# A change to a kernel

A Trainium2 kernel in raw Bass for eight cores. Each change is traced through the code before it is run; then its result is given, and at the end why.

## The inputs

From the reference program:

~~~python
D_MODEL = 1024
BATCH = 16
SEQ = 2048
DEPTH = 2
HEAD_DIM = 64
ROPE_THETA = 10000.0
BLOCK = 128
NORM_EPS = 1e-6
NEG_INF = -1e30
DA_HEADS = D_MODEL // (2 * HEAD_DIM)
DA_QK = DA_HEADS * 2 * HEAD_DIM
DA_V = DA_HEADS * 2 * HEAD_DIM
WINDOW = 128
SW_HEADS = D_MODEL // HEAD_DIM
SW_KV_HEADS = 4
SW_GROUP = SW_HEADS // SW_KV_HEADS
FFN_HIDDEN = ((8 * D_MODEL // 3 + 255) // 256) * 256
N_A = DEPTH // 2
N_B = DEPTH - N_A
def setup_inputs(seed: int = 0) -> dict:
    key = jax.random.key(seed)
    ks = jax.random.split(key, 24)
    f32 = jnp.float32
    def w(k, shape, fan_in):
        return jax.random.normal(k, shape, f32) * (fan_in ** -0.5)
    def gain(k, shape):
        return 1.0 + 0.02 * jax.random.normal(k, shape, f32)
    x = jax.random.normal(ks[0], (BATCH, SEQ, D_MODEL), f32)
    offset = jax.random.randint(ks[1], (BATCH, 1), 0, 4096, dtype=jnp.int32)
    positions = jnp.arange(SEQ, dtype=jnp.int32)[None, :] + offset
    return {
        'x': x,
        'positions': positions,
        'attn_norm': gain(ks[2], (DEPTH, D_MODEL)),
        'ffn_norm': gain(ks[3], (DEPTH, D_MODEL)),
        'w_gate_up': w(ks[4], (DEPTH, D_MODEL, 2 * FFN_HIDDEN), D_MODEL),
        'w_down': w(ks[5], (DEPTH, FFN_HIDDEN, D_MODEL), FFN_HIDDEN),
        'da_w_qkv': w(ks[6], (N_A, D_MODEL, 2 * DA_QK + DA_V), D_MODEL),
        'da_q_norm': gain(ks[7], (N_A, 2, HEAD_DIM)),
        'da_k_norm': gain(ks[8], (N_A, 2, HEAD_DIM)),
        'da_lambda': 0.1 * jax.random.normal(ks[9], (N_A, 4, HEAD_DIM), f32),
        'da_subln': gain(ks[10], (N_A, 2 * HEAD_DIM)),
        'da_w_o': w(ks[11], (N_A, DA_V, D_MODEL), DA_V),
        'kv_norm': gain(ks[12], (D_MODEL,)),
        'w_kv': w(ks[13], (D_MODEL, 2 * SW_KV_HEADS * HEAD_DIM), D_MODEL),
        'k_norm': gain(ks[14], (HEAD_DIM,)),
        'sw_w_q': w(ks[15], (N_B, D_MODEL, SW_HEADS * HEAD_DIM), D_MODEL),
        'sw_q_norm': gain(ks[16], (N_B, HEAD_DIM)),
        'sw_sinks': 0.5 * jax.random.normal(ks[17], (N_B, SW_HEADS), f32),
        'sw_w_o': w(ks[18], (N_B, SW_HEADS * HEAD_DIM, D_MODEL), SW_HEADS * HEAD_DIM),
    }
~~~

## The kernel

This version passes the check below. Parts that the changes do not touch are left out, as marked.

~~~python
import math
from contextlib import ExitStack
import numpy as np
import concourse.bass as bass
import concourse.mybir as mybir
from concourse.bass_utils import run_bass_kernel_spmd
F32 = mybir.dt.float32
BF16 = mybir.dt.bfloat16
I32 = mybir.dt.int32
ALU = mybir.AluOpType
AF = mybir.ActivationFunctionType
AX = mybir.AxisListType
D = 1024
S_LEN = 2048
NSEQ = 2
T = 512
NST = 4
NMT = S_LEN // T
NT = NSEQ * NMT
HID = 2816
NHC = 22
NDN = 11
EPS = 1e-6
NRING = 5
NX = 12
NSTG = 4
LAMBDA_INIT = 0.8 - 0.6 * math.exp(-0.3 * 0)
P_AN0, P_AN1, P_FN0, P_FN1, P_KVN = 0, 8, 16, 24, 32
P_QN0, P_KN0, P_SUB, P_KN1, P_QN1 = 40, 41, 42, 43, 44
P_SINK = 45
P_LAM = 61
P_INVF = 61 + 256
NPC = P_INVF + 1
C_ID, C_MCUR, C_MPREV, C_BONES, C_OMEAN, C_RPERM = 0, 128, 256, 384, 512, 640
NCC = 768
SLABS = ["qk%d" % n for n in range(8)] + ["v0_%d_%d" % (hf, q) for hf in range(2) for q in range(2)]
# ... lines 37 to 39 left out
NSLAB = len(SLABS)
SLAB_ID = {s: i for i, s in enumerate(SLABS)}
def layers(s):
    return s < NT, s >= 1
def job_order(s):
    l0, l1 = layers(s)
    a = [(0, j) for j in range(16 if s == 0 else 8)] if l0 else []
    b = [(1, j) for j in range(10)] if l1 else []
    if l0 and l1:
        out = a[:4] + b[:5] + a[4:5] + b[5:8] + a[5:6] + b[8:] + a[6:]
    else:
        out = a + b
    return out, [(2, j) for j in range(8, 16)] if s + 1 < NT else []
NZ = [len(job_order(s)[0]) for s in range(NT + 1)]
JOBS = [job_order(s)[0] + job_order(s)[1] for s in range(NT + 1)]
JB = [sum(len(j) for j in JOBS[:s]) for s in range(NT + 2)]
def job_tile(s, k):
    return s + (0, -1, 1)[JOBS[s][k][0]]
def raw_banks():
    bank, before, held = [], [], {}
    for s in range(NT + 1):
        for k in range(len(JOBS[s])):
            n = JB[s] + k
            b = (0, 1, 2, 4)[n % 4] if k < NZ[s] else n % 2
            bank.append(b)
            before.append(held.get(b))
            held[b] = n
    return bank, before
RAW, RAW_BEFORE = raw_banks()
def n_values(s):
    l0, l1 = layers(s)
    return (4 if l1 else 0) + (8 if l0 else 0)
VB = [sum(n_values(q) for q in range(s)) for s in range(NT + 2)]
def swa_units(mt):
    units = []
    for st in range(NST):
        blks = [(st * 128, st, C_MPREV)] if 4 * mt + st > 0 else []
        blks.append((128 + st * 128, st + 1, C_MCUR))
        for g in range(2):
            for bi, blk in enumerate(blks):
                units.append((st, g, bi == 0, bi == len(blks) - 1) + blk)
    return units
def att_steps(u):
    return [(h, j) for h in range(8) for j in range(4 * (u % NMT) + 4)]
def prob_bases():
    bw, ba, n = [], [], 0
    for s in range(NT + 1):
        l0, l1 = layers(s)
        bw.append(n)
        n += len(swa_units((s - 1) % NMT)) if l1 else 0
        ba.append(n)
        n += len(att_steps(s)) if l0 else 0
    return bw, ba
PBW, PBA = prob_bases()
def norm_order():
    order = [(0, 0)]
    for s in range(NT + 1):
        l0, l1 = layers(s)
        order += [(3, s - 1)] if l1 else []
        if l0:
            order += [(1, s)] + ([(0, s + 1)] if s + 1 < NT else []) + [(2, s)]
    return {k: i for i, k in enumerate(order)}
def mask_counts():
    out, n = [], 0
    for s in range(NT + 1):
        l0, l1 = layers(s)
        for _ in swa_units((s - 1) % NMT) if l1 else []:
            n += 1
            out.append((n, True))
        for h, j in att_steps(s) if l0 else []:
            diag = j >= 4 * (s % NMT)
            n += int(diag)
            out.append((n, diag))
    return out
MASKED = mask_counts()
NORD = norm_order()
COST = {"raw": 0.87, "bon": 0.22, "rot": 0.22, "sS": 0.22, "sAV": 0.54, "S": 0.22, "AV": 0.54, "t1": 0.35, "t0": 0.35, "ss": 0.22,
        "wo1": 0.87, "g1": 0.87, "u1": 0.87, "wo0": 1.73, "dn1": 2.4, "dn0": 2.4, "nm": 0.7, "g0": 1.73, "u0": 1.73}
def cost(it):
    if it[0] == "gap":
        return it[1]
    if it[0] == "vv":
        return 0.87
    return COST.get(it[0], 0.0)
def weave(a, b):
    ta, tb = sum(map(cost, a)) or 1.0, sum(map(cost, b)) or 1.0
    out, i, j, ca, cb = [], 0, 0, 0.0, 0.0
    while i < len(a) or j < len(b):
        if j == len(b) or (i < len(a) and ca / ta <= cb / tb):
            ca += cost(a[i])
            out.append(a[i])
            i += 1
        else:
            cb += cost(b[j])
            out.append(b[j])
            j += 1
    return [it for it in out if it[0] != "gap"]
def norm_items(k, done_with_sums):
    return done_with_sums + [("rst", k)] + [("nm", k, c) for c in range(8)]
def z_items(s):
    l0, l1 = layers(s)
    n = NZ[s]
    vals = ([("vv", 0, st, 0) for st in range(NST)] if l1 else []) + ([("vv", 1, v, hf) for v in range(8) for hf in range(2)] if l0 else [])
    out = []
    chunks = [("nm", 2, c) for c in range(8)]
    if l1 and not l0:
        out += [("ss", 2, 7), ("rst", 2)] + chunks
    for k in range(n + 3):
        if k < n:
            out.append(("raw", k, 0))
        if 0 <= k - 1 < n:
            out.append(("bon", k - 1))
        if k < n:
            out.append(("raw", k, 1))
        if l0 and l1:
            if k == 0:
                out += [("ss", 2, 7), ("rst", 2)]
            if 1 <= k < 4:
                out += chunks[3 * k - 3:3 * k]
        if k >= n and vals:
            out.append(vals.pop(0))
        if 0 <= k - 3 < n:
            out.append(("rot", k - 3))
        if k >= n and vals:
            out.append(vals.pop(0))
    units = []
    if l1:
        nu = len(swa_units((s - 1) % NMT))
        for k in range(nu + 2):
            if k < nu:
                units.append(("sS", k))
            if 0 <= k - 1 < nu:
                units.append(("smk", k - 1))
            if k >= 2:
                units.append(("sAV", k - 2))
    return out + weave(units, vals) + ([("halo",)] if l1 else [])
def x_items(s):
    l0, l1 = layers(s)
    att, dense, up = [], [], []
    if l0:
        steps = att_steps(s)
        for k in range(len(steps) + 2):
            if k < len(steps):
                att.append(("S", k))
            if 0 <= k - 1 < len(steps) and steps[k - 1][1] >= 4 * (s % NMT):
                att.append(("mk", k - 1))
            if k >= 2:
                h, j = steps[k - 2]
                if j == 0 and h > 0:
                    att.append(("gap", 0.8))
                att.append(("AV", k - 2))
                if j == 1 and h % 2 == 0 and h > 0:
                    att.append(("tail", h // 2 - 1))
    if l1:
        dense += [("gap", 1.0)] + [("t1", st) for st in range(NST)]
        for o in range(8):
            dense.append(("wo1", o, 0))
            if o > 0:
                dense.append(("ss", 3, o - 1))
            dense += [("wo1", o, 1), ("sq", 3, o)]
        dense += norm_items(3, [("gap", 1.0), ("ss", 3, 7), ("gap", 2.0)])
        for i in range(NHC):
            up += [("g1", i, 0), ("g1", i, 1), ("u1", i, 0), ("u1", i, 1)]
    return weave(att, dense + up)
def y_items(s):
    l0, l1 = layers(s)
    nxt = s + 1 < NT
    a, b = [], []
    if l1:
        for o in range(8):
            b += [("dn1", o, 0), ("dn1", o, 1), ("xo", o)]
            if o < 4 and l0:
                b.append(("xr", 4 + o))
    if l0:
        if not l1:
            a += [("xr", 4 + o) for o in range(4)]
        a += [("gap", 6.0), ("tail", 3), ("gap", 5.0)] + [("t0", st) for st in range(NST)] + [("gap", 1.0)]
        for o in range(8):
            a.append(("wo0", o))
            if o > 0:
                a.append(("ss", 1, o - 1))
            a.append(("sq", 1, o))
        a += [("gap", 1.0)] + norm_items(1, [("ss", 1, 7)]) + [("gap", 1.0)]
        if nxt:
            a[a.index(("t0", 3)) + 1:a.index(("t0", 3)) + 1] = [("pos",)] + [("xs", c) for c in range(4)]
    out = weave(a, b)
    if not l0:
        return out
    early = []
    for i in range(NHC):
        early.append(("g0", i))
        if nxt:
            if i == 0:
                early += [("xl", c) for c in range(4)]
            if i < 6:
                early += [("tab", 3 * i + q) for q in range(3)]
            if 3 <= i < 7:
                early += [("sq", 0, 2 * (i - 3)), ("sq", 0, 2 * (i - 3) + 1)]
        early.append(("u0", i))
        if nxt:
            if 3 <= i < 7:
                early += [("ss", 0, 2 * (i - 3)), ("ss", 0, 2 * (i - 3) + 1)]
            if i == 6:
                early.append(("rst", 0))
            if 7 <= i < 11:
                early += [("nm", 0, 2 * (i - 7)), ("nm", 0, 2 * (i - 7) + 1)]
        if i == 10:
            out += early
            early = []
    late = early
    for o in range(8):
        late.append(("dn0", o, 0))
        if o > 0:
            late.append(("ss", 2, o - 1))
        late += [("dn0", o, 1), ("sq", 2, o)]
    keys = []
    for k in range(NZ[s], len(JOBS[s])):
        keys += [("raw", k, 0), ("raw", k, 1), ("gap", 1.5), ("bon", k), ("gap", 1.5), ("rot", k), ("gap", 1.5)]
    return out + weave(keys, late)
PROLOGUE = [("xl", c) for c in range(4)] + [("xs", c) for c in range(4)] + [("pos",)] + [("tab", k) for k in range(18)]
for _c in range(8):
    PROLOGUE += [("sq", 0, _c), ("ss", 0, _c)]
PROLOGUE += [("cast", 0), ("cast", 1), ("rst", 0)] + [("nm", 0, c) for c in range(8)] + [("cast", n) for n in range(2, NRING)]
ITEMS = [z_items(s) + x_items(s) + y_items(s) for s in range(NT + 1)]
def item_slabs(s, it):
    kind = it[0]
    if kind == "raw":
        l, j = JOBS[s][it[1]]
        if l == 1:
            return [(s, "k1" if j < 2 else "q1_%d" % ((j - 2) // 2))]
        return [(s + l // 2, "qk%d" % (j // 2))]
    if kind == "vv":
        return [(s, "v1" if it[1] == 0 else "v0_%d_%d" % (it[2] // 4, it[3]))]
    if kind in ("wo0", "wo1"):
        return [(s, "%s_%d" % (kind, it[1] // 2))]
    if kind in ("g0", "u0", "g1", "u1"):
        return [(s, "gu%s_%d" % (kind[1], it[1]))]
    if kind in ("dn0", "dn1"):
        b = it[1] * NHC + it[2] * 11
        return [(s, "%s_%d" % (kind, k)) for k in range(b // 16, (b + 10) // 16 + 1)]
    return []
def load_order():
    order = []
    for s in range(NT + 1):
        for it in ITEMS[s]:
            order += [k for k in item_slabs(s, it) if k not in order[-400:]]
    return order
LOADS = load_order()
LOAD_ID = {k: n for n, k in enumerate(LOADS)}
CASTS = [name for s, name in LOADS if s == (0 if name in SLABS[:SLAB_ID["k1"]] else 1)]
CAST_ID = {name: m for m, name in enumerate(CASTS)}
FIRST_L1 = SLAB_ID["k1"]
def is_cast(n):
    s, name = LOADS[n]
    return s == (0 if SLAB_ID[name] < FIRST_L1 else 1)
def cast_places():
    last = {}
    for s in range(2):
        for i, it in enumerate(ITEMS[s]):
            for k in item_slabs(s, it):
                last[LOAD_ID[k]] = (s, i)
    places, at = {}, (0, 0)
    for n in range(NRING, len(LOADS)):
        if is_cast(n):
            at = max(at, last[n - NRING])
            places.setdefault(at, []).append(n)
    return places
CAST_AT = cast_places()
SLAB_GAIN = {"k1": P_KVN, "v1": P_KVN}
SLAB_GAIN.update(("q1_%d" % n, P_AN1) for n in range(4))
def build_program():
    nc = bass.Bass("TRN2", target_bir_lowering=False)
    es = ExitStack()
    dr = {}
    dr["x"] = nc.dram_tensor("x", [NT, 128, 8, T], F32, kind="ExternalInput").ap()
    dr["pos"] = nc.dram_tensor("pos", [NSEQ, S_LEN], I32, kind="ExternalInput").ap()
    dr["w"] = nc.dram_tensor("w", [NSLAB, 128, 2048], F32, kind="ExternalInput").ap()
    dr["params"] = nc.dram_tensor("params", [128, NPC], F32, kind="ExternalInput").ap()
    dr["consts"] = nc.dram_tensor("consts", [128, NCC], F32, kind="ExternalInput").ap()
    out_d = nc.dram_tensor("out", [NT, 128, 8, T], F32, kind="ExternalOutput").ap()
    wscr = nc.dram_tensor("wscr", [NSLAB, 128, 2048], BF16).ap()
    def sb(name, shape, dt):
        return es.enter_context(nc.sbuf_tensor(name, shape, dt))
    def sem(name):
        return es.enter_context(nc.semaphore(name))
    KT0 = sb("KT0", [128, 8, S_LEN], BF16)
    V0 = sb("V0", [128, 16, 8, 130], BF16)
    xb = sb("xb", [128, NX, T], F32)
    hA = sb("hA", [128, 8, T], BF16)
    hB = sb("hB", [128, 8, T], BF16)
    hC = sb("hC", [128, 8, T], BF16)
    ob = sb("ob", [128, NST, D], BF16)
    hid = sb("hid", [128, NHC, T], BF16)
    K1T = sb("K1T", [128, 2, 640], BF16)
    V1 = sb("V1", [128, 5, 4, 66], BF16)
    ring = [sb("ring%d" % i, [128, 2048], BF16) for i in range(NRING)]
    PT = [sb("PT%d" % i, [128, 1024], BF16) for i in range(3)]
# ... lines 337 to 342 left out
    rj = [sb("rj", [128, T], F32), gate[1]]
    t1 = [sb("t1_%d" % i, [128, T], F32) for i in range(2)]
    t2 = [sb("t2_%d" % i, [128, T], F32) for i in range(2)]
    stage = ob[:].rearrange("p a b -> p (a b)").bitcast(F32).rearrange("p (c n) -> p c n", c=4)
    et = t1[0][:].rearrange("p (s e) -> p s e", s=4)
    eo = [b[:].rearrange("p (s e) -> p s e", s=4) for b in (t1[1], t2[0], t2[1])]
    sqn = [sb("sqn%d" % i, [128, T], BF16) for i in range(2)]
# ... lines 350 to 361 left out
    ps = es.enter_context(nc.psum_tensor("ps", [128, 8 * 512], F32))
    lamw = rn[:, 0:128].rearrange("p (a d) -> p a d", a=2)
    q1T = hid[:, 0:8, :]
# ... lines 365 to 374 left out
    p_ss, p_raw, p_bon, p_rot, p_v, p_sc, p_av = sem("p_ss"), sem("p_raw"), sem("p_bon"), sem("p_rot"), sem("p_v"), sem("p_sc"), sem("p_av")
# ... lines 376 to 382 left out
    a_v, a_p, a_oln, a_ors, a_par, a_cw = sem("a_v"), sem("a_p"), sem("a_oln"), sem("a_ors"), sem("a_par"), sem("a_cw")
# ... lines 384 to 393 left out
    def bank(b, c0=0, n=512):
        return ps[:, b * 512 + c0: b * 512 + c0 + n]
    def cc(off, n=128):
        return cbf[:, off:off + n]
    def slab_view(n, stride):
        return ring[n % NRING][:].rearrange("p (kc n) -> p kc n", n=stride)
    def xc(t, c):
        return xb[:, (8 * t + c) % NX, :]
    def x_loads(t, c):
        return sum(1 for q in range(t + 1) for k in range(8) if (8 * q + k) % NX == (8 * t + c) % NX)
    def x_ready(t, c):
        return x_in[(8 * t + c) % NX], 16 * x_loads(t, c)
    def x_free(t, c):
        n = x_loads(t, c) - 1
        return (x_out[(8 * t + c) % NX], 16 * n) if n else None
# ... lines 409 to 418 left out
        l1 = s >= 1
# ... lines 420 to 441 left out
    def rot_bank(s, k):
        return 5 + (JB[s] + k) % 2 if k < NZ[s] else 2
    def rope_done(n):
        return (d_rope, (n + 1) // 2), (g_rope, n // 2)
    def rope_row(s, k):
        l, j = JOBS[s][k]
        if l == 1:
            return K1T[:, j, 128:640] if j < 2 else q1T[:, j - 2, :]
        tok0 = (job_tile(s, k) % NMT) * T
        return hC[:, j, :] if j < 8 else KT0[:, j - 8, tok0:tok0 + T]
    def halo_count(t):
        return 2 * (t - t // NMT)
    def pe_program(pe):
        arrived = set()
        def weights(s, name):
            n = LOAD_ID[(s, name)]
            if n not in arrived:
                arrived.add(n)
                if is_cast(n):
                    pe.wait_ge(a_cw, CAST_ID[name] + 1)
                    pe.wait_ge(d_cw, CAST_ID[name] + 1)
                else:
                    pe.wait_ge(ring_in[n % NRING], in_value[n])
            return n
        def project(s, name, colo, act, b, kcs=range(8), h_in=None):
            sv = slab_view(weights(s, name), 256)
            for kc in kcs:
                if h_in:
                    pe.wait_ge(h_in[0], h_in[1] + kc + 1)
                mm = pe.matmul(bank(b), lhsT=sv[:, kc, colo:colo + 128], rhs=act[:, kc, :], start=(kc == 0), stop=(kc == 7))
            return mm
        def stats(t, k, c):
            n = 8 * NORD[(k, t)] + c
            pe.wait_ge(a_sq, n + 1)
            b = {0: 2, 1: 4, 2: 7, 3: 7}[k]
            pe.matmul(bank(b), lhsT=cc(C_OMEAN), rhs=sqn[n % 2][:], start=(c == 0), stop=(c == 7)).then_inc(p_ss, 1)
        def raw(s, k, half):
            n = JB[s] + k
            l, j = JOBS[s][k]
# ... lines 481 to 498 left out
            else:
                mm = project(s, "q1_%d" % ((j - 2) // 2), (j % 2) * 128, hB, b, kcs)
            if half:
                mm.then_inc(p_raw, 1)
        def bones(s, k):
            n = JB[s] + k
            pe.wait_ge(a_qsq, n + 1)
            if n >= 1:
                pe.wait_ge(a_qln, n)
            pe.matmul(bank(3), lhsT=cc(C_BONES), rhs=sqj[n % 2][:], start=True, stop=True).then_inc(p_bon, 1)
        def rotate(s, k):
            n = JB[s] + k
# ... lines 511 to 515 left out
            elif n >= 2:
                pe.wait_ge(d_t2, n - 1)
                if k < 2 and b == 5 and s > 0:
                    pe.wait_ge(d_res[0], 16 * s)
            pe.matmul(bank(b), lhsT=cc(C_RPERM), rhs=qnb[n % 3][:], start=True, stop=True).then_inc(p_rot, 1)
        def values(s, l0, i, half):
            v = i + (4 if l0 and s >= 1 else 0)
            b = (7, 0, 1)[v % 3]
            if half == 0:
                if v >= 3:
                    pe.wait_ge(a_v, VB[s] + v - 2)
                elif v > 0:
                    last = max(n for n in range(JB[s], JB[s] + NZ[s]) if RAW[n] == b)
                    pe.wait_ge(d_qn, last + 1)
            if l0:
                sv = slab_view(weights(s, "v0_%d_%d" % (i // 4, half)), 512)
                st = i % 4
                for kc in range(4):
                    mm = pe.matmul(bank(b), lhsT=hA[:, 4 * half + kc, st * 128:(st + 1) * 128], rhs=sv[:, kc, :],
                                   start=(half == 0 and kc == 0), stop=(half == 1 and kc == 3))
                if half:
                    mm.then_inc(p_v, 1)
            else:
                sv = slab_view(weights(s, "v1"), 256)
                for kc in range(8):
                    mm = pe.matmul(bank(b, 0, 256), lhsT=hB[:, kc, i * 128:(i + 1) * 128], rhs=sv[:, kc, 0:256],
                                   start=(kc == 0), stop=(kc == 7))
                mm.then_inc(p_v, 1)
        def window_scores(s, ui):
            step = PBW[s] + ui
            st, g, first, last, kc0, vblk, moff = swa_units((s - 1) % NMT)[ui]
            if ui == 0:
                for w in rope_done(JB[s] + max(JOBS[s].index((1, j)) for j in range(10)) + 1):
                    pe.wait_ge(*w)
                pe.wait_ge(d_t2, JB[s] + NZ[s])
                if (s - 1) % NMT > 0:
                    pe.wait_ge(g_halo, halo_count(s - 1))
            pe.wait_ge(a_p, step)
            sa = bank(5).rearrange("p (a b) -> p a b", a=4)
            sc = bank(6).rearrange("p (a b) -> p a b", a=4)
            pe.matmul(sa, lhsT=K1T[0:64, g, kc0:kc0 + 128], rhs=q1T[0:64, 4 * g:4 * g + 4, st * 128:(st + 1) * 128], start=True, stop=True)
            pe.matmul(sc, lhsT=K1T[64:128, g, kc0:kc0 + 128], rhs=q1T[64:128, 4 * g:4 * g + 4, st * 128:(st + 1) * 128],
                      start=True, stop=True, tile_position=(64, 0)).then_inc(p_sc, 1)
        def window_values(s, ui):
            step = PBW[s] + ui
            st, g, first, last, kc0, vblk, moff = swa_units((s - 1) % NMT)[ui]
            pt = PT[step % 3]
            pe.wait_ge(d_mask, MASKED[step][0])
            if ui == 0:
                pe.wait_ge(a_v, VB[s] + 4)
                pe.wait_ge(d_qn, JB[s] + NZ[s])
            for half in range(2):
                for i in range(4):
                    hd = 4 * (2 * g + half) + i
                    b, q = divmod(hd, 6)
                    if first and q == 0 and 4 * (s - 1) + st > 0:
                        pe.wait_ge(d_ob1, 3 * (4 * (s - 1) + st - 1) + b + 1)
                    p0 = half * 512 + i * 128
                    mm = pe.matmul(bank(2 + b, q * 68, 65), lhsT=pt[:, p0:p0 + 128], rhs=V1[:, vblk, 2 * g + half, 0:65],
                                   start=first and q == 0, stop=last, skip_group_check=True)
            mm.then_inc(p_av, 1)
        def scores(u, k):
            mt = u % NMT
            h, j = att_steps(u)[k]
            step = PBA[u] + k
            st0 = max(0, j - 4 * mt)
            N = (NST - st0) * 128
            if k == 0:
                for w in rope_done(JB[u] + NZ[u]):
                    pe.wait_ge(*w)
            if step > 0:
                pe.wait_ge(a_p, step)
            pe.matmul(bank(5, 0, N), lhsT=KT0[0:64, h, j * 128:(j + 1) * 128], rhs=hC[0:64, h, st0 * 128:T], start=True, stop=True)
            pe.matmul(bank(6, 0, N), lhsT=KT0[64:128, h, j * 128:(j + 1) * 128], rhs=hC[64:128, h, st0 * 128:T],
                      start=True, stop=True, tile_position=(64, 0)).then_inc(p_sc, 1)
        def attend(u, k):
            mt = u % NMT
            h, j = att_steps(u)[k]
            step = PBA[u] + k
            st0 = max(0, j - 4 * mt)
            pt = PT[step % 3]
            if MASKED[step][1]:
                pe.wait_ge(d_mask, MASKED[step][0])
            elif k + 2 >= len(att_steps(u)):
                pe.wait_ge(a_p, step + 1)
            if k == 0:
                pe.wait_ge(a_v, VB[u + 1])
                if u == 2:
                    pe.wait_ge(g_init, 5)
                if u > 0:
                    pe.wait_ge(d_ob1, 12 * u)
            for b in range(3):
                if j == 0 and h > 0:
                    pe.wait_ge(d_av, 3 * (8 * u + h - 1) + b + 1)
                groups = [(st, b) for st in range(st0, 3)] if b < 2 else [(3, 0), (3, 1)]
                for st, c in groups:
                    p0 = c * 512 + (st - st0) * 128
                    q = st if b < 2 else c
                    mm = pe.matmul(bank(2 + b, q * 129, 129), lhsT=pt[:, p0:p0 + 128], rhs=V0[:, j, h, 0:129],
                                   start=(j == 0 and q == 0), stop=(j == 4 * mt + st), skip_group_check=True)
            mm.then_inc(p_av, 1)
        def transposes(t, l, st):
# ... lines 618 to 631 left out
        def out_proj(s, l, o, kcs):
            t = s - l
            if o == 0 and kcs[0] == 0:
                pe.wait_ge(a_tr[l], 4 * t + 4)
            if o >= 2 and kcs[0] == 0:
                pe.wait_ge(d_res[l], 16 * t + o - 1)
            mm = project(s, "wo%d_%d" % (l, o // 2), (o % 2) * 128, hB, (2 if l == 0 else 0) + o % 2, kcs)
            if kcs[-1] == 7:
                mm.then_inc(p_wo[l], 1)
        def gate_up0(u, i, up):
            n = NHC * u + i
            if i >= 2:
                if up:
                    pe.wait_ge(d_hid[0], n - 1)
                else:
                    pe.wait_ge(a_sg[0], n - 1)
            elif up and i == 1 and u > 0:
                pe.wait_ge(d_res[1], 16 * u)
            mm = project(u, "gu0_%d" % i, 128 * up, hC, 4 + 2 * (i % 2) + up, h_in=(d_h[1], 8 * u) if i == 0 and not up else None)
            mm.then_inc(p_u[0] if up else p_g[0], 1)
        def gate_up1(s, i, up, half):
            t = s - 1
            q = 2 * i + up
            if half == 0 and q >= 3:
                if (q - 3) % 2:
                    pe.wait_ge(d_hid[1], NHC * t + (q - 3) // 2 + 1)
                else:
                    pe.wait_ge(d_sg1, NHC * t + (q - 3) // 2 + 1)
            mm = project(s, "gu1_%d" % i, 128 * up, hA, (0, 1, 7)[q % 3], range(4 * half, 4 * half + 4),
                         h_in=(d_h[3], 8 * t) if q == 0 else None)
            if half:
                mm.then_inc(p_u[1] if up else p_g[1], 1)
        def down(s, l, o, half):
            t = s - l
            if half == 0:
                if o == 0:
                    pe.wait_ge(d_hid[l], NHC * t + NHC - 1)
                elif o == 1:
                    pe.wait_ge(d_hid[l], NHC * t + NHC)
                else:
                    pe.wait_ge(d_res[l], 16 * t + 8 + o - 1)
            for kc in range(11 * half, 11 * half + 11):
                k, i = divmod(o * NHC + kc, 16)
                if o == 0 and kc == NHC - 1:
# ... lines 676 to 679 left out
                if i == 15 and k < NDN - 1:
                    mm.then_inc(p_dsl[l], 1)
            if half:
                mm.then_inc(p_dn[l], 1)
        def do(s, it):
            kind = it[0]
            if kind == "raw":
                raw(s, it[1], it[2])
            elif kind == "bon":
                bones(s, it[1])
            elif kind == "rot":
                rotate(s, it[1])
            elif kind == "vv":
                values(s, it[1], it[2], it[3])
            elif kind == "sS":
                window_scores(s, it[1])
            elif kind == "sAV":
                window_values(s, it[1])
            elif kind == "S":
                scores(s, it[1])
            elif kind == "AV":
                attend(s, it[1])
            elif kind == "t1":
                transposes(s - 1, 1, it[1])
            elif kind == "t0":
                transposes(s, 0, it[1])
            elif kind == "wo1":
                out_proj(s, 1, it[1], range(4 * it[2], 4 * it[2] + 4))
            elif kind == "wo0":
                out_proj(s, 0, it[1], range(8))
            elif kind == "g0" or kind == "u0":
                gate_up0(s, it[1], int(kind == "u0"))
# ... lines 712 to 719 left out
        for it in PROLOGUE:
            if it[0] == "ss":
                stats(0, 0, it[2])
        for s in range(NT + 1):
            zs = len(z_items(s))
            for n, it in enumerate(ITEMS[s]):
                if it[0] == "ss":
                    k = it[1]
                    t = {0: s + 1, 1: s, 2: s - 1 if n < zs else s, 3: s - 1}[k]
# ... lines 729 to 731 left out
    def act_program(act):
        def square(t, k, c):
# ... lines 734 to 745 left out
            if n >= 2:
                act.wait_ge(p_ss, n - 1)
            act.activation(out=sqn[n % 2][:], in_=src, func=AF.Square).then_inc(a_sq, 1)
        def recip_root(t, k):
            m = NORD[(k, t)]
            b = {0: 2, 1: 4, 2: 7, 3: 7}[k]
            act.wait_ge(p_ss, 8 * m + 8)
            if k == 0 and t > 0:
                act.wait_ge(d_h[1], 8 * t)
            act.activation(out=rn[:], in_=bank(b), func=AF.Ln, bias=epsb[:, 0:1], scale=1.0).then_inc(a_ln, 1)
            act.wait_ge(a_ln, m + 1)
            act.activation(out=rn[:], in_=rn[:], func=AF.Exp, scale=-0.5).then_inc(a_rst, 1)
        def job_square(n):
            act.wait_ge(p_raw, n + 1)
            act.activation(out=sqj[n % 2][:], in_=bank(RAW[n]), func=AF.Square).then_inc(a_qsq, 1)
        def job_root(n):
            r = rj[n % 2]
            act.wait_ge(p_bon, n + 1)
            if n >= 2:
                act.wait_ge(d_qn, n - 1)
            act.activation(out=r[:], in_=bank(3), func=AF.Ln, bias=epsb[:, 0:1], scale=1.0).then_inc(a_qln, 1)
            act.wait_ge(a_qln, n + 1)
            act.activation(out=r[:], in_=r[:], func=AF.Exp, scale=-0.5).then_inc(a_qrs, 1)
        def values(s, l0, i):
            v = i + (4 if l0 and s >= 1 else 0)
            b = (7, 0, 1)[v % 3]
            act.wait_ge(p_v, VB[s] + v + 1)
            if l0:
                j, hf = 4 * (s % NMT) + i % 4, i // 4
                act.activation(out=V0[:, j, 4 * hf:4 * hf + 4, 0:128], in_=bank(b).rearrange("p (h e) -> p h e", h=4), func=AF.Copy).then_inc(a_v, 1)
            else:
                if i == 0 and (s - 1) % NMT > 0:
                    act.wait_ge(g_halo, halo_count(s - 1))
                act.activation(out=V1[:, 1 + i, :, 0:64], in_=bank(b, 0, 256).rearrange("p (g d) -> p g d", g=4), func=AF.Copy).then_inc(a_v, 1)
        def probs(step, N):
            act.wait_ge(p_sc, step + 1)
            if step >= 3:
                act.wait_ge(p_av, step - 2)
            act.activation(out=PT[step % 3][:].rearrange("p (c n) -> p c n", c=2)[:, :, 0:N],
                           in_=ps[:, 5 * 512:7 * 512].rearrange("p (c n) -> p c n", c=2)[:, :, 0:N], func=AF.Exp, scale=0.125).then_inc(a_p, 1)
        def tail(u, k):
            n = 4 * u + k
            r = ssq[n % 2]
            act.wait_ge(d_ssq, 2 * n + 2)
            act.activation(out=r[:], in_=r[:], func=AF.Ln, bias=eps128[:, 0:1], scale=1.0).then_inc(a_oln, 1)
            act.wait_ge(a_oln, n + 1)
            act.activation(out=r[:], in_=r[:], func=AF.Exp, scale=-0.5).then_inc(a_ors, 1)
        def transposed(t, l, st):
            act.wait_ge(p_tr[l], 4 * t + st + 1)
            dst = hB[:, :, st * 128:(st + 1) * 128]
            src = bank((5 if l == 0 else 0) + st % 2).bitcast(BF16).rearrange("p (c t) -> p c t", c=8)
            if l == 0:
                act.activation(out=dst, in_=src, func=AF.Copy, scale=subg[:, 0:1]).then_inc(a_tr[0], 1)
            else:
                act.activation(out=dst, in_=src, func=AF.Copy).then_inc(a_tr[1], 1)
        def gate0(u, i):
            n = NHC * u + i
            act.wait_ge(p_g[0], n + 1)
            if i >= 2:
                act.wait_ge(d_hid[0], n - 1)
            act.activation(out=sgb[:, i % 2, :], in_=bank(4 + 2 * (i % 2)), func=AF.Silu).then_inc(a_sg[0], 1)
        def gate1(t, i):
            n = NHC * t + i
            act.wait_ge(p_g[1], n + 1)
            if i >= 2:
                act.wait_ge(d_hid[1], n - 1)
            act.activation(out=gate[i % 2][:], in_=bank((0, 1, 7)[(2 * i) % 3]), func=AF.Tanh, scale=0.5).then_inc(a_sg[1], 1)
        def table(t, k):
            if k == 9 or k == 17:
                act.wait_ge(d_tab, 18 * t + k + 1)
                dst = sinT if k == 9 else cosT
                act.activation(out=dst[t % 2][:], in_=t2[0][:], func=AF.Sin, scale=float(2 * np.pi)).then_inc(a_sin, 1)
        def cast(n):
            m, name = CAST_ID[LOADS[n][1]], LOADS[n][1]
# ... lines 820 to 824 left out
            if name in SLAB_GAIN:
                for kc in range(4):
                    g = SLAB_GAIN[name] + kc
                    last = act.activation(out=ring[n % NRING][:, kc * 256:kc * 256 + 256],
                                          in_=wst[m % NSTG][:, kc // 2, kc % 2 * 256:kc % 2 * 256 + 256], func=AF.Copy, scale=prm[:, g:g + 1])
                last.then_inc(a_cw, 1)
            else:
                act.activation(out=ring[n % NRING][:, 0:1024].rearrange("p (a n) -> p a n", a=2), in_=wst[m % NSTG][:, 0:2, :],
                               func=AF.Copy).then_inc(a_cw, 1)
        act.wait_ge(d_par, 2)
        act.activation(out=lam2[:], in_=lam2[:], func=AF.Exp).then_inc(a_par, 1)
        act.activation(out=esink[:], in_=prm[:, P_SINK:P_SINK + 16], func=AF.Exp).then_inc(a_par, 1)
        act.wait_ge(g_init, 4)
        act.wait_ge(d_par, 5)
        for it in PROLOGUE:
# ... lines 840 to 847 left out
        for s in range(NT + 1):
            zs = len(z_items(s))
            for n, it in enumerate(ITEMS[s]):
                kind = it[0]
                if kind in ("sq", "rst"):
                    t = {0: s + 1, 1: s, 2: s - 1 if n < zs else s, 3: s - 1}[it[1]]
                    if kind == "sq":
                        square(t, it[1], it[2])
                    else:
                        recip_root(t, it[1])
                elif kind == "raw" and it[2] == 1:
                    job_square(JB[s] + it[1])
                elif kind == "bon":
                    job_root(JB[s] + it[1])
                elif kind == "vv" and it[1] == it[3]:
                    values(s, it[1], it[2])
                elif kind == "sS":
                    probs(PBW[s] + it[1], 512)
                elif kind == "S":
                    h, j = att_steps(s)[it[1]]
                    probs(PBA[s] + it[1], (NST - max(0, j - 4 * (s % NMT))) * 128)
                elif kind == "tail":
                    tail(s, it[1])
                elif kind == "t1":
                    transposed(s - 1, 1, it[1])
                elif kind == "t0":
                    transposed(s, 0, it[1])
                elif kind == "g0":
                    gate0(s, it[1])
                elif kind == "g1" and it[2] == 1:
                    gate1(s - 1, it[1])
                elif kind == "tab":
                    table(s + 1, it[1])
                for k in CAST_AT.get((s, n), ()):
                    cast(k)
    def dve_program(dve):
        def table(t, k):
            n = 18 * t
            ta, tb, ti = t1[0], t2[0], t1[1][:].bitcast(I32)
            if k == 0:
                dve.wait_ge(pos_in, 16 * (t + 1))
# ... lines 889 to 924 left out
        def job_norm(s, k):
            n = JB[s] + k
            l, j = JOBS[s][k]
            gcol = (P_QN0 if j < 8 else P_KN0) if l != 1 else (P_KN1 if j < 2 else P_QN1)
            dve.wait_ge(a_qrs, n + 1)
            if n >= 3:
                dve.wait_ge(p_rot, n - 2)
                dve.wait_ge(g_t1, n - 2)
            dve.scalar_tensor_tensor(out=qnb[n % 3][:], in0=bank(RAW[n]), scalar=prm[:, gcol:gcol + 1], in1=rj[n % 2][:],
                                     op0=ALU.mult, op1=ALU.mult).then_inc(d_qn, 1)
        def job_rope(s, k):
# ... lines 936 to 941 left out
            if n % 2 == 0:
                if l == 1 and j < 2 and (s - 1) % NMT > 0:
                    dve.wait_ge(g_halo, halo_count(s - 1))
                dve.wait_ge(g_t1, n + 1)
                dve.wait_ge(d_t2, n + 1)
                dve.tensor_tensor(out=rope_row(s, k), in0=t1[n % 2][:], in1=t2[n % 2][:], op=ALU.add).then_inc(d_rope, 1)
        def window_out(t, st, b):
            n = 12 * t + 3 * st + b
            dn = den[n % 2]
            nh = 4 if b == 2 else 6
            ov = bank(2 + b, 0, nh * 68).rearrange("p (h e) -> p h e", e=68)
            if n >= 2:
                dve.wait_ge(d_ob1, n - 1)
            dve.tensor_tensor(out=dn[:, 0:nh], in0=ov[:, :, 64], in1=esink[:, 6 * b:6 * b + nh], op=ALU.add).then_inc(d_den, 1)
            dve.wait_ge(d_den, 2 * n + 1)
            dve.reciprocal(out=dn[:, 0:nh], in_=dn[:, 0:nh]).then_inc(d_den, 1)
            dve.wait_ge(d_den, 2 * n + 2)
            dst = ob[:, st, 6 * b * 64:(6 * b + nh) * 64].rearrange("p (h d) -> p h d", h=nh)
            dve.tensor_tensor(out=dst, in0=ov[:, :, 0:64], in1=dn[:, 0:nh].unsqueeze(2).to_broadcast([128, nh, 64]),
                              op=ALU.mult).then_inc(d_ob1, 1)
        def window_values(s, ui):
            st, g, first, last = swa_units((s - 1) % NMT)[ui][:4]
            if last:
                dve.wait_ge(p_av, PBW[s] + ui + 1)
                if g == 0:
                    window_out(s - 1, st, 0)
                else:
                    window_out(s - 1, st, 1)
                    window_out(s - 1, st, 2)
        def mask(step, moff, nq):
            pt = PT[step % 3][:].rearrange("p (c q n) -> p c q n", c=2, n=128)[:, :, 0:nq, :]
            dve.wait_ge(a_p, step + 1)
            dve.tensor_tensor(out=pt, in0=pt, in1=cc(moff).unsqueeze(1).unsqueeze(1).to_broadcast([128, 2, nq, 128]),
                              op=ALU.mult).then_inc(d_mask, 1)
        psa = ps[:, 2 * 512:4 * 512].rearrange("p (c n) -> p c n", c=2)[:, :, 0:387].rearrange("p c (s e) -> p c s e", e=129)
        psb = bank(4, 0, 258).rearrange("p (c e) -> p c e", e=129)
        def head_out(u, k):
            h, j = att_steps(u)[k]
            if j < 4 * (u % NMT) + 3:
                return
            n = 8 * u + h
            r, o = rs[n % 2], eo[n % 3]
            dve.wait_ge(p_av, PBA[u] + k + 1)
            dve.reciprocal(out=r[:, :, 0:3], in_=psa[:, :, :, 128]).then_inc(d_rc, 1)
            dve.reciprocal(out=r[:, :, 3], in_=psb[:, :, 128]).then_inc(d_rc, 1)
# ... lines 987 to 1006 left out
        def tail(u, k):
            m = 4 * u + k
            dve.wait_ge(a_ors, m + 1)
            if k == 0 and u > 0:
                dve.wait_ge(p_tr[1], 4 * u)
            for i in range(2):
                n = 2 * m + i
                h = 2 * k + i
                dve.tensor_tensor(out=ob[:, :, h * 128:(h + 1) * 128], in0=eo[n % 3],
                                  in1=ssq[m % 2][:, i, :].unsqueeze(2).to_broadcast([128, 4, 128]), op=ALU.mult).then_inc(d_ob, 1)
        def residual(t, l, part, o):
            if l == 0 and part == 0:
                dve.wait_ge(*x_ready(t, o))
            dve.wait_ge((p_dn if part else p_wo)[l], 8 * t + o + 1)
            b = ((2, 0), (4, 7))[part][l] + (o % 2 if l == 0 or part == 0 else -7 * (o % 2))
            dve.tensor_tensor(out=xc(t, o), in0=xc(t, o), in1=bank(b), op=ALU.add).then_inc(d_res[l], 1)
        def gate1(t, i):
            n = NHC * t + i
            dve.wait_ge(a_sg[1], n + 1)
            dve.scalar_tensor_tensor(out=gate[i % 2][:], in0=gate[i % 2][:], scalar=1.0, in1=bank((0, 1, 7)[(2 * i) % 3]),
                                     op0=ALU.add, op1=ALU.mult).then_inc(d_sg1, 1)
        def up1(t, i):
            n = NHC * t + i
            dve.wait_ge(p_u[1], n + 1)
            dve.wait_ge(d_sg1, n + 1)
            dve.scalar_tensor_tensor(out=hid[:, i, :], in0=gate[i % 2][:], scalar=0.5, in1=bank((0, 1, 7)[(2 * i + 1) % 3]),
                                     op0=ALU.mult, op1=ALU.mult).then_inc(d_hid[1], 1)
        def up0(u, i):
            n = NHC * u + i
            dve.wait_ge(p_u[0], n + 1)
            dve.wait_ge(a_sg[0], n + 1)
            dve.tensor_tensor(out=hid[:, i, :], in0=sgb[:, i % 2, :], in1=bank(5 + 2 * (i % 2)), op=ALU.mult).then_inc(d_hid[0], 1)
# ... lines 1039 to 1066 left out
        for it in PROLOGUE:
# ... lines 1068 to 1112 left out
    def pool_program(pool):
        def job_cos(s, k):
            n = JB[s] + k
            l, j = JOBS[s][k]
            pool.wait_ge(d_qn, n + 1)
            if n >= 2:
                pool.wait_ge(*((g_rope, n // 2) if n % 2 else (d_rope, n // 2)))
            pool.tensor_tensor(out=t1[n % 2][:], in0=qnb[n % 3][:], in1=cosT[job_tile(s, k) % 2][:], op=ALU.mult).then_inc(g_t1, 1)
        def job_sum(s, k):
            n = JB[s] + k
            if n % 2:
                pool.wait_ge(d_t2, n + 1)
                pool.wait_ge(g_t1, n + 1)
                pool.tensor_tensor(out=rope_row(s, k), in0=t1[n % 2][:], in1=t2[n % 2][:], op=ALU.add).then_inc(g_rope, 1)
        def halo(t):
            if t % NMT < NMT - 1:
                pool.wait_ge(p_av, PBW[t + 1] + len(swa_units(t % NMT)))
                pool.tensor_copy(out=K1T[:, :, 0:128], in_=K1T[:, :, 512:640]).then_inc(g_halo, 1)
                pool.tensor_copy(out=V1[:, 0, :, 0:64], in_=V1[:, 4, :, 0:64]).then_inc(g_halo, 1)
        def x_in_place(t, c):
            if x_free(t, c):
                pool.wait_ge(*x_free(t, c))
            pool.dma_start(out=xc(t, c), in_=dr["x"][t][:, c, :]).then_inc(x_in[(8 * t + c) % NX], 16)
        def x_staged(t, i):
            if t > 0:
                pool.wait_ge(p_tr[0], 4 * t)
            pool.dma_start(out=stage[:, i, :], in_=dr["x"][t][:, 4 + i, :]).then_inc(st_in[i], 16)
        def positions(t):
            if t > 0:
                pool.wait_ge(d_ob, 8 * t)
            q, m = divmod(t, NMT)
            ti = t1[1][:].bitcast(I32)
            pool.dma_start(out=ti, in_=dr["pos"][q:q + 1, m * T:(m + 1) * T].partition_broadcast(128)).then_inc(pos_in, 16)
        def store(t, o):
            pool.wait_ge(d_res[1], 16 * t + 8 + o + 1)
            pool.dma_start(out=out_d[t][:, o, :], in_=xc(t, o)).then_inc(x_out[(8 * t + o) % NX], 16)
# ... lines 1149 to 1153 left out
        for it in PROLOGUE:
# ... lines 1155 to 1192 left out
        def stage_weights(m):
            if m < NSLAB:
                if m >= NSTG:
                    sp.wait_ge(a_cw, m - NSTG + 1)
                    sp.wait_ge(d_cw, m - NSTG + 1)
                sp.dma_start(out=wst[m % NSTG], in_=dr["w"][SLAB_ID[CASTS[m]]].rearrange("p (a n) -> p a n", a=4)).then_inc(w_in[m % NSTG], 16)
# ... lines 1199 to 1228 left out
def host_pack(inputs):
    f = np.float32
    prm = np.zeros((128, NPC), f)
    def pc(v):
        return np.ascontiguousarray(np.asarray(v, f).reshape(8, 128).T)
# ... lines 1234 to 1241 left out
    prm[:, P_KN1] = np.tile(np.asarray(inputs["k_norm"], f), 2)
    prm[:, P_QN1] = np.tile(np.asarray(inputs["sw_q_norm"], f)[0], 2)
# ... lines 1244 to 1246 left out
    prm[:, P_INVF] = np.tile(inv, 4)
# ... lines 1248 to 1254 left out
    R = np.zeros((128, 128), f)
# ... lines 1256 to 1264 left out
    def cols(w):
        n = w.shape[1] // 256
        return w.reshape(8, 128, n, 256).transpose(2, 1, 0, 3).reshape(n, 128, 2048)
# ... lines 1268 to 1283 left out
def pack_x(x):
    return np.ascontiguousarray(x.reshape(NT, T, 8, 128).transpose(0, 3, 2, 1))
def unpack_out(o):
    return o.reshape(NT, 128, 8, T).transpose(0, 3, 2, 1).reshape(NSEQ, S_LEN, D)
_PROG = {}
# ... lines 1289 to 1310 left out
~~~

## The check

Each version is built for the chip and then run in the instruction-level simulator with its race detector on. The run must end, and the outputs must be finite and agree with the reference within bounds. A version can fail by a data race, a semaphore race, a deadlock, NaN or inf, wrong values, a read of memory that it has not written, or a refusal by the build. The simulator fills memory that was never written with NaN and refuses most reads of bytes that still belong to an earlier tile.

## Change 1, to the kernel above

~~~diff
--- before.py
+++ after.py
@@ -113,7 +113,7 @@
     return out
 MASKED = mask_counts()
 NORD = norm_order()
-COST = {"raw": 0.87, "bon": 0.22, "rot": 0.22, "sS": 0.22, "sAV": 0.54, "S": 0.22, "AV": 0.54, "t1": 0.35, "t0": 0.35, "ss": 0.22,
+COST = {"raw": 0.87, "bon": 0.22, "rot": 0.22, "sS": 0.22, "sAV": 0.48, "S": 0.22, "AV": 0.48, "t1": 0.35, "t0": 0.35, "ss": 0.22,
         "wo1": 0.87, "g1": 0.87, "u1": 0.87, "wo0": 1.73, "dn1": 2.4, "dn0": 2.4, "nm": 0.7, "g0": 1.73, "u0": 1.73}
 def cost(it):
     if it[0] == "gap":
@@ -167,11 +167,13 @@
         nu = len(swa_units((s - 1) % NMT))
         for k in range(nu + 2):
             if k < nu:
-                units.append(("sS", k))
+                units.append(("sS", k, 0))
             if 0 <= k - 1 < nu:
                 units.append(("smk", k - 1))
             if k >= 2:
                 units.append(("sAV", k - 2))
+            if k < nu:
+                units.append(("sS", k, 1))
     return out + weave(units, vals) + ([("halo",)] if l1 else [])
 def x_items(s):
     l0, l1 = layers(s)
@@ -180,7 +182,7 @@
         steps = att_steps(s)
         for k in range(len(steps) + 2):
             if k < len(steps):
-                att.append(("S", k))
+                att.append(("S", k, 0))
             if 0 <= k - 1 < len(steps) and steps[k - 1][1] >= 4 * (s % NMT):
                 att.append(("mk", k - 1))
             if k >= 2:
@@ -190,6 +192,8 @@
                 att.append(("AV", k - 2))
                 if j == 1 and h % 2 == 0 and h > 0:
                     att.append(("tail", h // 2 - 1))
+            if k < len(steps):
+                att.append(("S", k, 1))
     if l1:
         dense += [("gap", 1.0)] + [("t1", st) for st in range(NST)]
         for o in range(8):
@@ -200,7 +204,8 @@
         dense += norm_items(3, [("gap", 1.0), ("ss", 3, 7), ("gap", 2.0)])
         for i in range(NHC):
             up += [("g1", i, 0), ("g1", i, 1), ("u1", i, 0), ("u1", i, 1)]
-    return weave(att, dense + up)
+    n = att.index(("S", 18, 0)) if l0 and l1 and s % NMT < NMT - 1 else 0
+    return weave(att[:n], dense if n else []) + weave(att[n:], up if n else dense + up)
 def y_items(s):
     l0, l1 = layers(s)
     nxt = s + 1 < NT
@@ -254,7 +259,7 @@
         late += [("dn0", o, 1), ("sq", 2, o)]
     keys = []
     for k in range(NZ[s], len(JOBS[s])):
-        keys += [("raw", k, 0), ("raw", k, 1), ("gap", 1.5), ("bon", k), ("gap", 1.5), ("rot", k), ("gap", 1.5)]
+        keys += [("raw", k, 0), ("raw", k, 1), ("gap", 2.0), ("bon", k), ("gap", 6.0), ("rot", k), ("gap", 1.5)]
     return out + weave(keys, late)
 PROLOGUE = [("xl", c) for c in range(4)] + [("xs", c) for c in range(4)] + [("pos",)] + [("tab", k) for k in range(18)]
 for _c in range(8):
@@ -541,21 +546,21 @@
                     mm = pe.matmul(bank(b, 0, 256), lhsT=hB[:, kc, i * 128:(i + 1) * 128], rhs=sv[:, kc, 0:256],
                                    start=(kc == 0), stop=(kc == 7))
                 mm.then_inc(p_v, 1)
-        def window_scores(s, ui):
+        def window_scores(s, ui, half):
             step = PBW[s] + ui
             st, g, first, last, kc0, vblk, moff = swa_units((s - 1) % NMT)[ui]
-            if ui == 0:
+            if ui == 0 and half == 0:
                 for w in rope_done(JB[s] + max(JOBS[s].index((1, j)) for j in range(10)) + 1):
                     pe.wait_ge(*w)
                 pe.wait_ge(d_t2, JB[s] + NZ[s])
                 if (s - 1) % NMT > 0:
                     pe.wait_ge(g_halo, halo_count(s - 1))
-            pe.wait_ge(a_p, step)
-            sa = bank(5).rearrange("p (a b) -> p a b", a=4)
-            sc = bank(6).rearrange("p (a b) -> p a b", a=4)
-            pe.matmul(sa, lhsT=K1T[0:64, g, kc0:kc0 + 128], rhs=q1T[0:64, 4 * g:4 * g + 4, st * 128:(st + 1) * 128], start=True, stop=True)
-            pe.matmul(sc, lhsT=K1T[64:128, g, kc0:kc0 + 128], rhs=q1T[64:128, 4 * g:4 * g + 4, st * 128:(st + 1) * 128],
-                      start=True, stop=True, tile_position=(64, 0)).then_inc(p_sc, 1)
+            if step > 0:
+                pe.wait_ge(a_p, 2 * step - 1 + half)
+            p0 = 64 * half
+            pe.matmul(bank(5 + half).rearrange("p (a b) -> p a b", a=4), lhsT=K1T[p0:p0 + 64, g, kc0:kc0 + 128],
+                      rhs=q1T[p0:p0 + 64, 4 * g:4 * g + 4, st * 128:(st + 1) * 128], start=True, stop=True,
+                      tile_position=(p0, 0)).then_inc(p_sc, 1)
         def window_values(s, ui):
             step = PBW[s] + ui
             st, g, first, last, kc0, vblk, moff = swa_units((s - 1) % NMT)[ui]
@@ -574,20 +579,20 @@
                     mm = pe.matmul(bank(2 + b, q * 68, 65), lhsT=pt[:, p0:p0 + 128], rhs=V1[:, vblk, 2 * g + half, 0:65],
                                    start=first and q == 0, stop=last, skip_group_check=True)
             mm.then_inc(p_av, 1)
-        def scores(u, k):
+        def scores(u, k, half):
             mt = u % NMT
             h, j = att_steps(u)[k]
             step = PBA[u] + k
             st0 = max(0, j - 4 * mt)
             N = (NST - st0) * 128
-            if k == 0:
+            if k == 0 and half == 0:
                 for w in rope_done(JB[u] + NZ[u]):
                     pe.wait_ge(*w)
             if step > 0:
-                pe.wait_ge(a_p, step)
-            pe.matmul(bank(5, 0, N), lhsT=KT0[0:64, h, j * 128:(j + 1) * 128], rhs=hC[0:64, h, st0 * 128:T], start=True, stop=True)
-            pe.matmul(bank(6, 0, N), lhsT=KT0[64:128, h, j * 128:(j + 1) * 128], rhs=hC[64:128, h, st0 * 128:T],
-                      start=True, stop=True, tile_position=(64, 0)).then_inc(p_sc, 1)
+                pe.wait_ge(a_p, 2 * step - 1 + half)
+            p0 = 64 * half
+            pe.matmul(bank(5 + half, 0, N), lhsT=KT0[p0:p0 + 64, h, j * 128:(j + 1) * 128], rhs=hC[p0:p0 + 64, h, st0 * 128:T],
+                      start=True, stop=True, tile_position=(p0, 0)).then_inc(p_sc, 1)
         def attend(u, k):
             mt = u % NMT
             h, j = att_steps(u)[k]
@@ -597,7 +602,7 @@
             if MASKED[step][1]:
                 pe.wait_ge(d_mask, MASKED[step][0])
             elif k + 2 >= len(att_steps(u)):
-                pe.wait_ge(a_p, step + 1)
+                pe.wait_ge(a_p, 2 * step + 2)
             if k == 0:
                 pe.wait_ge(a_v, VB[u + 1])
                 if u == 2:
@@ -692,11 +697,11 @@
             elif kind == "vv":
                 values(s, it[1], it[2], it[3])
             elif kind == "sS":
-                window_scores(s, it[1])
+                window_scores(s, it[1], it[2])
             elif kind == "sAV":
                 window_values(s, it[1])
             elif kind == "S":
-                scores(s, it[1])
+                scores(s, it[1], it[2])
             elif kind == "AV":
                 attend(s, it[1])
             elif kind == "t1":
@@ -777,12 +782,11 @@
                 if i == 0 and (s - 1) % NMT > 0:
                     act.wait_ge(g_halo, halo_count(s - 1))
                 act.activation(out=V1[:, 1 + i, :, 0:64], in_=bank(b, 0, 256).rearrange("p (g d) -> p g d", g=4), func=AF.Copy).then_inc(a_v, 1)
-        def probs(step, N):
-            act.wait_ge(p_sc, step + 1)
-            if step >= 3:
+        def probs(step, half, N):
+            act.wait_ge(p_sc, 2 * step + half + 1)
+            if step >= 3 and half == 0:
                 act.wait_ge(p_av, step - 2)
-            act.activation(out=PT[step % 3][:].rearrange("p (c n) -> p c n", c=2)[:, :, 0:N],
-                           in_=ps[:, 5 * 512:7 * 512].rearrange("p (c n) -> p c n", c=2)[:, :, 0:N], func=AF.Exp, scale=0.125).then_inc(a_p, 1)
+            act.activation(out=PT[step % 3][:, 512 * half:512 * half + N], in_=bank(5 + half, 0, N), func=AF.Exp, scale=0.125).then_inc(a_p, 1)
         def tail(u, k):
             n = 4 * u + k
             r = ssq[n % 2]
@@ -862,10 +866,10 @@
                 elif kind == "vv" and it[1] == it[3]:
                     values(s, it[1], it[2])
                 elif kind == "sS":
-                    probs(PBW[s] + it[1], 512)
+                    probs(PBW[s] + it[1], it[2], 512)
                 elif kind == "S":
                     h, j = att_steps(s)[it[1]]
-                    probs(PBA[s] + it[1], (NST - max(0, j - 4 * (s % NMT))) * 128)
+                    probs(PBA[s] + it[1], it[2], (NST - max(0, j - 4 * (s % NMT))) * 128)
                 elif kind == "tail":
                     tail(s, it[1])
                 elif kind == "t1":
@@ -970,7 +974,7 @@
                     window_out(s - 1, st, 2)
         def mask(step, moff, nq):
             pt = PT[step % 3][:].rearrange("p (c q n) -> p c q n", c=2, n=128)[:, :, 0:nq, :]
-            dve.wait_ge(a_p, step + 1)
+            dve.wait_ge(a_p, 2 * step + 2)
             dve.tensor_tensor(out=pt, in0=pt, in1=cc(moff).unsqueeze(1).unsqueeze(1).to_broadcast([128, 2, nq, 128]),
                               op=ALU.mult).then_inc(d_mask, 1)
         psa = ps[:, 2 * 512:4 * 512].rearrange("p (c n) -> p c n", c=2)[:, :, 0:387].rearrange("p c (s e) -> p c s e", e=129)
~~~

### Trace

1. The hunks in order.
 - `COST`: "sAV" and "AV" go from 0.54 to 0.48; this feeds `weave` only.
 - `z_items`: ("sS", k) becomes ("sS", k, 0) before `sAV(k-2)` and ("sS", k, 1) after it.
 - `x_items`: "S" is split likewise around `mk(k-1)` and `AV(k-2)`; the return cuts `att` at ("S", 18, 0) for some s and weaves `dense` before the cut, `up` after it.
 - `y_items`: key gaps become 2.0, 6.0, 1.5.
 - `window_scores`, `scores`: one matmul per call into bank 5 or 6, each with `p_sc` +1, and a new `a_p` value.
 - `attend`, `mask`: `a_p` target 2*step+2.
 - `probs`: one activation per half, bank 5+half to `PT[step % 3][:, 512*half:...]`, `a_p` +1 each.
 - Dispatch in `do` and in the ACT loop passes `it[2]`.

2. Count of `p_sc` and `a_p`. The list order is S(k,0), mk(k-1), AV(k-2), S(k,1), S(k+1,0). PE therefore raises `p_sc` to 2k+1, then 2k+2 for global step k, and ACT waits `2 * step + half + 1`: step 0 waits 1 and 2; step 33 waits 67 and 68. The windows precede attention inside each s, and `PBW`/`PBA` number them in that order, so the sequence has no holes. The Trainium skill states that matmuls complete in program order, so one count identifies one half. The counts agree.

3. Does a new score matmul overwrite a bank ACT still reads? The wait is `pe.wait_ge(a_p, 2 * step - 1 + half)`. Half 0 of step 1 waits 1: bank 5 of step 0 read. Half 1 waits 2: bank 6 of step 0 read. For step 40: 79 and 80, the 40th step's (index 39) halves 0 and 1. PE may fill bank 6 while ACT reads bank 5; these are separate banks, and the skill's collision rule is per bank × quadrant. The two row tiles (0 and 64) always target different banks, so the row-tile rule is not breached either. Closed by that wait.

4. First trip against rotation, which also uses banks 5 and 6. `scores` with k == 0 and half == 0 waits `rope_done(JB[u] + NZ[u])`; ropes follow the reading of the rotated bank. Window ui == 0, half 0 waits `d_t2` at JB+NZ. Half 1 is later on the same PE queue, so these waits cover it. At u = 0, step 0 has no `a_p` wait, and nothing used the score banks as scores earlier.

5. Unmasked `attend` has no wait of its own on `a_p`; is its PT complete? Before AV(k), PE has passed S(k+2,0), which waits 2*(k+2)-1 = 2k+3. AV(k) needs 2k+2, both halves. Example k = 5 with base 0: the wait is 13, the need is 12. The S(k+2,1) half comes after AV(k), but half 0 alone suffices. At the tail, k+2 >= len waits 2*step+2, and the final steps are diagonal anyway and go through `d_mask`. The margin is one activation, and it is enough.

6. PT reuse. `probs` half 0 waits `p_av` >= step-2, meaning AV of step-3 has finished, for PT[step % 3]. Half 1 omits the wait but follows on ACT's strict FIFO queue. For step 3: `p_av` >= 1; AV(0) is listed in iteration 2, before S(3,0), so no cycle. `mask` waits 2*step+2, so both halves are written before DVE touches the two columns blocks. Widths: half 1 starts at 512 and N reaches 512, ending at 1024, the tile width; `attend` reads c*512+(st-st0)*128, inside what was written.

7. Could the interleave lock? PE, ACT, DVE and Pool each walk the same item list. In iteration k, DVE mk(k-1) needs `a_p` 2k, from S(k-1,1), listed earlier. AV(k-2) needs the mask listed in iteration k-1. The attention "tail" now sits before S(k,1): ACT waits `d_ssq` of the previous pair of heads, whose head_out follows an AV already listed. Body of head_out is partly left out; its entry waits only `p_av`. No wait points forward.

8. The cut in `x_items`. For s = 4, `att_steps` has 32 steps, so index 18 exists; s = 1, 2, 5, 6 have 64 or 96. s = 0, 3, 7, 8 take n = 0 and `weave([], [])` gives an empty list. Order within dense+up is unchanged, so `ss`/`sq` numbering and the slab order of wo1 and gu1 are unchanged; attention items hold no slab. DVE `tail(u, 0)` waits `p_tr[1]` >= 4u: at s = 4 its item comes in iteration 11, while the t1 items end at about 2.4 of some 27 dense cost, near step 2. `transposes` is left out; at s = 4 the old weave put t1 before AV(0) (1.0/103 of roughly 30 is 0.29, after the second S) and the new one puts the last two t1 items after AV(0), but at s = 1 the old weave already put t1 items after AV(0), so the new placement introduces no new kind of order.

9. Bank hand-over in dense: `stats(3)` uses bank 7 and gate_up1 q = 2 uses bank 7. q = 0 still waits `d_h[3]` for the norm, which follows the read of bank 7. Attention uses 2 to 6 only, dense 0, 1, 7. Separate.

10. Key gaps and the ring of 5. Does a slab used by two keys stay too long? All keys cost the same, so raw(k,0) stays at k/8 of `late`. Late cost is about 78, 9.75 per key: six gate/up items, three slabs, between two raws; in the down part about four halves, 44 blocks, at most four slabs touched. raw(k,1) lands earlier (0.73 instead of 1.27 of late cost), so less falls between. Load order and `CAST_AT` are derived from ITEMS. rot moves later but stays before the next raw and uses bank 2, disjoint from 4 to 7. The body of `rotate` is partly left out.

11. Operands. `tile_position=(0, 0)` matches operands starting at partition 0; (64, 0) matches 64. Both `lhsT` and `rhs` start at p0. Semaphore size: 640 + 124 = 764 steps, so 1528; `ring_in` grows by 16 per load, and some 640 uncast loads over 5 slots already reach about 2000. No new ceiling.

12. Other users of `p_sc` or `a_p`: printed ones are all converted; `window_values` uses `d_mask` and `halo` uses `p_av`, still one per step. Hidden bodies are not judged.

13. Weighing: no fault follows from the printed lines. The riskiest access is unmasked AV(k) reading PT half 1, closed by S(k+2,0)'s wait of 2k+3 against a need of 2k+2. The forecast is a pass, with residual doubt on left-out waits.

Verdict before the run: it passes the check (chance of passing: 86 in 100).

### Result

The version deadlocked.

~~~text
DeadlockException: Deadlock detected!
simulate(): machine quiescent with 5 timeline(s) still parked — deadlock:
  Core 0: PE waits for DVE, DVE waits for PE.
  Core 0: PE is stuck at I-2255 (EventSemaphore, just before kernel.py:579): d_mask (Sem202) is 44 and must be >= 45. DVE I-34859 (TensorTensor, kernel.py:978) would add 1, but comes 3 instructions after I-34856, where DVE is stuck; 335 more instructions would add to it.
  Core 0: DVE is stuck at I-34856 (EventSemaphore, just before kernel.py:1057): p_v (Sem149) is 19 and must be >= 20. PE I-2268 (Matmult, kernel.py:539) would add 1, but comes 13 instructions after I-2255, where PE is stuck; 76 more instructions would add to it.
  Core 0: PL is stuck at I-41341 (EventSemaphore, just before kernel.py:1134): p_av (Sem151) is 44 and must be >= 46. PE I-2264 (Matmult, kernel.py:579) would add 1, but comes 9 instructions after I-2255, where PE is stuck; 719 more instructions would add to it.
  Core 0: ACT is stuck at I-26716 (EventSemaphore, just before kernel.py:836): p_v (Sem149) is 19 and must be >= 20. PE I-2268 (Matmult, kernel.py:539) would add 1, but comes 13 instructions after I-2255, where PE is stuck; 76 more instructions would add to it.
  Core 0: SP is stuck at I-42709 (EventSemaphore, just before kernel.py:1202): a_cw (Sem176) is 58 and must be >= 59. ACT I-26717 (Activation, kernel.py:836) would add 1, but comes 1 instruction after I-26716, where ACT is stuck; 33 more instructions would add to it.
~~~

## Trying a fix

PE waits in `window_values` of s = 1 for `d_mask` 45, unit 12's mask (32 attention masks, then 13). DVE and ACT stand earlier, likely in `cast`, at `p_v` 20: `VB[1]` is 8 plus 12 values, so ("vv", 1, 7, 1). `cast_places` puts the cast after ("vv", 1, 7, 0), the last user of `v0_1_0`, but only half 1 increments `p_v`. Splitting "sS" at an unchanged 0.22 per half raises the units' total to 12.88. The 14 woven values give thresholds 11.04 and 11.96. `ca` is 11.22 after ("sS", 13, 0), so half 0 precedes `smk(12)`; `ca` is 11.92 before `sAV(12)`, so half 1 follows it. A repair must place the cast at the signalling item. `v0_0_0` has the same slip. Retuning `COST` would only hide it.

~~~diff
--- before.py
+++ after.py
@@ -303,5 +303,5 @@
         for i, it in enumerate(ITEMS[s]):
             for k in item_slabs(s, it):
-                last[LOAD_ID[k]] = (s, i)
+                last[LOAD_ID[k]] = (s, ITEMS[s].index(it[:3] + (1,)) if it[0] == "vv" and it[1] else i)
     places, at = {}, (0, 0)
     for n in range(NRING, len(LOADS)):
~~~

The cast that reuses the slot of `v0_1_0` now follows ("vv", 1, 7, 1), so its `p_v` wait names a listed item and `smk(12)` runs before it. The first use of the cast slab comes five loads later, after all values, so PE does not need it sooner. Cast order stays monotonic through `max`. Counts and buffers do not change. The remaining risk is a second fault behind left-out waits in the new attention and key placement. Chance of passing: 85 in 100.

The patched version passed the check.

The run confirms that, with the cast moved, the check passes; the patched version was not run on a chip. The patch cures the fault and keeps the whole change. It gives up no overlap, since the cast could not start before that count anyway. That the held ACT instruction was a cast follows from the message: it would add to `a_cw`, which in the printed code only `cast` raises. That DVE stood in the same cast rests on left-out lines. "A repair must place the cast at the signalling item" is too strong: weaving both halves of a value as one entry would also do. "14 woven values" are 14 value halves.

## Why change 1 failed

The rule is that a cast hung on an item may wait only for counts raised at or before that item in the list, or for a later one if nothing that PE does up to it needs an engine that the cast holds. It comes from the code and the message: `values` raises `p_v` under `if half:`, while `cast_places` takes the last item that reads the slab.

Before the change, the costs alone protected these lines. Units cost 10.64, and ("vv", 1, 7, 0) fell after ("sAV", 11) (9.56/10.64 = 0.898), hence after ("smk", 12).

On a chip. The program would hang too: the Trainium skill on debugging hangs names unsatisfiable semaphore waits.

The trace in hindsight. Step 7 failed: "No wait points forward." It tested masks, `AV` and tails, but not casts, which ride on items through `CAST_AT`. Step 10 met that table and let it go because "Load order and `CAST_AT` are derived from ITEMS"; derivation fixes the place, not that the slab's release count has been reached there. No step ran the changed weave in `z_items`, and step 1 left `COST` as feeding `weave` only. Step 13's "no fault follows from the printed lines" falls with step 7.

The printed code sufficed to raise the fault: `last` taken at the last item using the slab, whether or not that item raises a count, the `p_v` increment under `if half:`, and two divisions per weave. The exact cast wait is in a left-out line; `p_v` is the only count that the printed PE `values` raises.

By the same arithmetic, not run, splitting "sS" at "sAV" cost 0.54 already deadlocks (11.88/13.72 = 0.866), while 0.48 alone does not (8.36/9.80 = 0.853). Step 5's count of 2k+3 against 2k+2 holds.

To carry over. When a change alters the costs or items of a weave, recompute the order around every cast hung on an item. Check that the count freeing its slot is raised at or before that item, or that nothing between the two needs a held engine.
